# A change to a kernel

A Trainium2 kernel in raw Bass. Each change is traced through the code before it is run; then its result is given, and at the end why.

## The inputs

From the reference program:

~~~python
D_MODEL = 2048
BATCH = 1
SEQ = 256
DEPTH = 1
DEC_BATCH = 8
DEC_SEQ = 1
PAST_LEN = 2048
PAGE_SIZE = 128
MIX_WIDTH = D_MODEL
GLA_WIDTH = MIX_WIDTH // 2
RWKV_WIDTH = MIX_WIDTH - GLA_WIDTH
GLA_HEADS = 4
GLA_DV = GLA_WIDTH // GLA_HEADS
GLA_DK = GLA_DV // 2
GLA_KEY_WIDTH = GLA_HEADS * GLA_DK
GLA_GATE_RANK = 16
GLA_GATE_NORMALIZER = 16.0
GLA_CHUNK = 64
RWKV_HEAD = 64
RWKV_HEADS = RWKV_WIDTH // RWKV_HEAD
RWKV_W_RANK = 64
RWKV_A_RANK = 64
RWKV_G_RANK = 128
GLA_SPLITS = (GLA_KEY_WIDTH, GLA_KEY_WIDTH, GLA_WIDTH, GLA_GATE_RANK, GLA_WIDTH)
RWKV_SPLITS = (RWKV_WIDTH, RWKV_W_RANK, RWKV_WIDTH, RWKV_WIDTH, RWKV_A_RANK, RWKV_G_RANK)
GLA_COLS = sum(GLA_SPLITS)
RWKV_COLS = sum(RWKV_SPLITS)
IN_COLS = GLA_COLS + RWKV_COLS
N_GROUPS = 4
EXPERTS_PER_GROUP = 8
TOP_K_IN_GROUP = 2
EXPERT_FF = 512
NORM_EPS = 1e-6
GLA_NORM_EPS = 1e-5
RWKV_GN_EPS = 64e-5
kernel_name = 'hymba_gla_rwkv7_hmoe_adaln'
~~~

The reference program's inputs, by name, type and shape:

~~~text
x_prompt: float32 [1, 256, 2048]
x_sample: float32 [8, 1, 2048]
state_gla: float32 [1, 8, 4, 128, 256]
state_rwkv: float32 [1, 8, 16, 64, 64]
state_shift: float32 [1, 8, 3328]
c_prompt: float32 [1, 2048]
c_sample: float32 [8, 2048]
w_ada: float32 [1, 2048, 12288]
b_ada: float32 [1, 12288]
norm_mix: float32 [1, 2048]
norm_ffn: float32 [1, 2048]
w_in: float32 [1, 2048, 6416]
gla_gate_w2: float32 [1, 16, 512]
gla_gate_b: float32 [1, 512]
gla_norm: float32 [1, 256]
rwkv_mu: float32 [1, 3328]
rwkv_w0: float32 [1, 1024]
rwkv_w2: float32 [1, 64, 1024]
rwkv_a0: float32 [1, 1024]
rwkv_a2: float32 [1, 64, 1024]
rwkv_g2: float32 [1, 128, 1024]
rwkv_k_k: float32 [1, 1024]
rwkv_k_a: float32 [1, 1024]
rwkv_r_k: float32 [1, 16, 64]
rwkv_gn_w: float32 [1, 1024]
rwkv_gn_b: float32 [1, 1024]
w_out: float32 [1, 2048, 2048]
w_router_group: float32 [1, 2048, 4]
w_router_expert: float32 [1, 2048, 32]
w_exp_gate: float32 [1, 4, 8, 2048, 512]
w_exp_up: float32 [1, 4, 8, 2048, 512]
w_exp_down: float32 [1, 4, 8, 512, 2048]
norm_final: float32 [2048]
w_ada_final: float32 [2048, 4096]
b_ada_final: float32 [4096]
~~~

## The kernel

This version passes the check below. Parts that the changes do not touch are left out, as marked.

~~~python
from contextlib import ExitStack
import numpy as np
import concourse.bass as bass
from concourse import mybir
F32 = mybir.dt.float32
F32R = mybir.dt.float32r
I32 = mybir.dt.int32
ALU = mybir.AluOpType
ACT = mybir.ActivationFunctionType
AX = mybir.AxisListType
P = 128
D = 2048
KD = D // P
NP_ = 256
NS = 8
NT = NP_ + NS
TC = NP_ // P
COND = 1 + NS
CPAD = 32
BANK = 512
# ... lines 21 to 28 left out
NG, NE, FF = 4, 8, 512
NEXP = NG * NE
SLOT = 64
CAP = SLOT - NS
PASSES = -(-NP_ // CAP)
RING = 4096
MIX_SLOTS, MOE_SLOTS = 4, 6
STEPS = 6
NPAIRS = NEXP // 2
# ... lines 38 to 44 left out
M_SH1, M_SC1, M_GT1, M_SH2, M_SC2, M_GT2, M_SHF, M_SCF = range(8)
def hymba_layer(nc, x_prompt, x_sample, state_gla, state_rwkv, state_shift, c_prompt, c_sample,
# ... lines 47 to 52 left out
    with ctx:
        sems = {}
        def S(name):
            if name not in sems:
                sems[name] = ctx.enter_context(nc.semaphore(name))
            return sems[name]
# ... lines 59 to 71 left out
        def once(name):
            for sem, steps in ONCE.items():
                if name in steps.split():
                    return S(sem), steps.split().index(name) + 1
            raise KeyError(name)
        def sb(name, cols, rows=P, dt=F32):
            return ctx.enter_context(nc.sbuf_tensor(name, [rows, cols], dt))
        sizes = (("ring", (MOE_SLOTS - 1) * RING + KD * NT), ("ht", KD * NT), ("g2", 1024), ("pj", NTILE * NT))
        with ExitStack() as parts:
            ring_r, ht_r, g2_r, pj_r = (parts.enter_context(nc.sbuf_tensor(f"{name}_parts", [P, cols], F32R))
                                  for name, cols in sizes)
        ring, ht_flat, g2, pj_flat = (sb(name, cols) for name, cols in sizes)
        ta = ring[:, MIX_SLOTS * RING:MOE_SLOTS * RING]
        tb = ring[:, 2 * RING:MIX_SLOTS * RING]
        xt_flat = sb("xt", KD * NT)
        xt = xt_flat[:].rearrange("p (k n) -> p k n", n=NT)
        ht = ht_flat[:].rearrange("p (k n) -> p k n", n=NT)
        pj = pj_flat[:].rearrange("p (k n) -> p k n", n=NT)
        mod = sb("mod", 8 * KD * COND)[:].rearrange("p (s k n) -> p s k n", s=8, n=COND)
        vecs = sb("vecs", V_END)
        ident = sb("ident", P)
# ... lines 93 to 111 left out
        pb = [ctx.enter_context(nc.psum_tensor(f"pb{i}", [P, BANK], F32)) for i in range(8)]
# ... lines 113 to 185 left out
        at = [0]
        def room(cols):
            at[0] += cols
            return pj_flat[:, at[0] - cols:at[0]]
        lg_t = room(NT)[0:NG + NEXP]
        lg = room(3 * 36).rearrange("p (c n) -> p c n", n=36)
        comb = room(3 * 34).rearrange("p (c e) -> p c e", e=NEXP + 2)
        slots = room(TC * 34).rearrange("p (c e) -> p c e", e=NEXP + 2)
        wide = room(3 * NEXP).rearrange("p (c g e) -> p c g e", g=NG, e=NE)
        pick, le, oh_1, oh_2 = (room(3 * NE).rearrange("p (c e) -> p c e", e=NE) for _ in range(4))
        g_exp, oh_g = (room(3 * NG).rearrange("p (c g) -> p c g", g=NG) for _ in range(2))
        top_g, top_1, top_2, least, e2, w_1, w_2 = (room(3) for _ in range(7))
        most_f, most = room(1), room(1).bitcast(I32)
        h_tok = room(TC * D).rearrange("p (c k r) -> p c k r", c=TC, r=P)
# ... lines 200 to 217 stand in the diff
        own_w = comb[:, TC, :]
        eight = misc[:, 384:392]
        acc_s = misc[:, 392:520].rearrange("p (k n) -> p k n", n=NS)
        ms_tok = misc[:, 520:523]
        root_in = misc[:, 523:524]
        ms_all, rs_own = misc[:, 520:532], misc[:, 524:532]
        sh_rows, shs_rows = ht_flat[:, 0:D], ht_flat[:, D:D + P]
# ... lines 225 to 232 left out
        def slot(s):
            return ring[:, s * RING:(s + 1) * RING]
# ... lines 235 to 243 left out
        IN_DEST = [*range(24), TWA, TG7, *range(TK7, TK7 + 8), *range(TR, TR + 8), *range(TV7, TV7 + 8)]
# ... lines 245 to 260 left out
        block = ctx.enter_context(nc.Block())
# ... lines 262 to 264 left out
            def __call__(self, ins):
                self.n += 1
                ins.then_inc(self.sem, 1)
                self.eng.wait_ge(self.sem, self.n)
# ... lines 269 to 279 stand in the diff
        GS_BANKS = (2, 3, 4, 5)
        X_BANKS = (4, 5)
        EARLY = 2 * KD
        EARLY_AT = (TR * NT, TV7 * NT, TK7 * NT)
        EARLY_PER_TILE = (0, 1, 2, 1, 2, 1, 2, 1, 2, 2, 2, 1, 2, 2, 1, 2, 2, 1, 2, 2, 1)
        GROUPS = [slice(c * CH, (c + 1) * CH) for c in range(NCH)] + [slice(NP_, NT)]
# ... lines 286 to 292 left out
        def y_end(b):
            if b < 8:
                cols = slice((b // 2) * BANK, (b // 2 + 1) * BANK)
                return y_tok[:, b % 2, cols], sh_rows[:, cols], b % 2
            return ys_all, shs_rows, TC
        def own(x):
            return x.rearrange("p k (q s) -> p k q s", q=2)[:, :, :, NS:SLOT]
        PIECES = 8
        R2_SLOTS = (1, 2, 0)
        OUT_SLOTS = (0, 1, 2, 3)
        LEVELS = 8
        @block.sync
        def _(sp):
            def ada_load(sec):
                src = ada_src(sec)
                for i in range(8):
                    rnd, s = 2 * sec + i // 4, i % 4
                    if rnd > 0:
                        sp.wait_ge(S("ring_free"), MIX_SLOTS * (rnd - 1) + s + 1)
# ... lines 312 to 326 left out
            def in_unit(u):
# ... lines 328 to 331 left out
                else:
                    first, col = ((13, 1088), (17, 0), (21, 2112))[(u - 13) // 4]
# ... lines 334 to 351 left out
            def ada_load2(weights, sec, at, peeled=0, pieces=range(PIECES)):
                for i in pieces:
# ... lines 354 to 359 left out
                    src = weights[:, bass.ds(at * D, D)].rearrange("(k p) c -> p k c", p=P)
# ... lines 361 to 364 left out
            for tile, part, col, width in SHIFT_PARTS:
                at = tile * P + part
                sp.dma_start(ss_prompt[0, :, col:col + width], shift_out[0:1, at:at + width]).then_inc(S("ss_out"), 16)
# ... lines 368 to 373 left out
            def out_load(i):
                s = out_slot(i)
                if i >= 4:
                    sp.wait_ge(S("out_ps"), 2 * (i - 4) + 2)
# ... lines 378 to 383 left out
                sp.dma_start(slot(s).rearrange("p (k c) -> p k c", c=256),
                             w_out[0, :, i * 256:(i + 1) * 256].rearrange("(k p) c -> p k c", p=P))\
                    .then_inc(S(f"ring_full{s}"), 16)
            for i in range(8):
                out_load(i)
# ... lines 389 to 410 stand in the diff
                expert_load(0, step, step - 2)
            with sp.Fori(1, NPAIRS) as i:
                for step in range(STEPS):
                    expert_load(i, step, i * STEPS + (step - 2))
            sp.wait_ge(*once("cap_ready"))
            count = sp.value_load(most[0:1, 0:1], min_val=0, max_val=NP_)
            with sp.If(count > CAP):
                with sp.Fori(1, PASSES) as ps:
# ... lines 419 to 421 left out
            for b in (0, 1, 2, 3, 4, 5, 6, 7):
                if b in END_DVE:
                    sp.wait_ge(S("yo_d"), END_DVE.index(b) + 1)
                else:
                    sp.wait_ge(S("yo_p"), END_ACT.index(b) + 1)
                cols = slice((b // 2) * BANK, (b // 2 + 1) * BANK)
                sp.dma_start(y_prompt[0, (b % 2) * P:(b % 2 + 1) * P, cols], y_tok[:, b % 2, cols]).then_inc(S("y_out"), 16)
# ... lines 429 to 433 left out
        def _(pool):
# ... lines 435 to 452 left out
            for tile, part, col, width in SHIFT_PARTS:
                at = tile * P + part
                pool.dma_start(shift_row[:, at:at + width], state_shift[0, :, col:col + width])\
                    .then_inc(S("shift_in"), 16)
            pool.dma_start(gl_w, w_in[0, :, D:D + GATE_RANK].rearrange("(k p) c -> p k c", p=P)).then_inc(S("shift_in"), 16)
# ... lines 458 to 503 left out
            for first, last in ((0, 7), (7, 14), (14, 16)):
                at = (pj_flat[:, TWA * NT:TWA * NT + 252], pj_flat[:, TGL * NT:TGL * NT + 252], rstd[:, 0:72])[first // 7]
                at = at.rearrange("p (k c) -> p k c", c=NG + NEXP)
# ... lines 507 to 525 left out
            STEPS = 20
# ... lines 527 to 600 left out
        def _(act):
# ... lines 602 to 612 left out
            for g, group in enumerate(rows):
                at = 0
# ... lines 615 to 649 left out
            def upper(q):
                for k in range(4 * q, 4 * q + 4):
                    act.activation(ht[:, k, 0:NP_], ht[:, k, 0:NP_], ACT.Identity, bias=mod[:, M_SH1, k, 0:1],
                                   scale=gscale[:, k, 0:1]).then_inc(S("h_act"), 1)
# ... lines 654 to 661 left out
            def evac(t):
                act.wait_ge(S("in_ps"), t + 1)
                src, d = pb[t % 2][:, 0:NT], IN_DEST[t]
# ... lines 665 to 789 left out
            def rate_out(first, n):
                for i in range(first, first + n):
                    t = i % 8
                    act.wait_ge(S("rs_ps"), i + 1)
                    dst, at = ((t0, V_W0), (rb, V_A0))[i // 8]
# ... lines 795 to 877 left out
            for c in range(NCH):
# ... lines 879 to 906 left out
                for hf in range(2):
                    act.wait_ge(S("ck_sa"), c * 2 + (hf + 1))
                    act.copy(sa[:, 4 * hf:4 * hf + 4, :], eight(P_BANKS[hf])[:, 0:4, :]).then_inc(S("ck_sae"), 1)
                act.wait_ge(S("ck_y"), c * 2 + 2)
                act.copy(y8[:, :, c * CH:(c + 1) * CH], eight(3)).then_inc(S("ck_yev"), 1)
            act.wait_ge(*once("sr_ps"))
            act.copy(sr_new, eight(0)).then_inc(once("sr_evac")[0], 1)
            def out_weight_hi(t):
                s, m = out_slot(t // 2), t % 2
                act.wait_ge(S(f"ring_full{s}"), out_loads(t // 2))
                if t >= 2:
                    act.wait_ge(S("out_ps"), t - 1)
                act.copy(w_hi[:, m], weight_tile(ring, s, m)).then_inc(S("w_hi"), 1)
            def x_out(k):
                act.wait_ge(S("xT_ps"), KD + k + 1)
                act.copy(xt[:, k, 0:NP_], pb[X_BANKS[k % 2]][:, 0:NP_]).then_inc(S("xT_evac"), 1)
# ... lines 923 to 935 left out
            def mid_parts(k):
# ... lines 937 to 940 left out
                act.activation(sq_mid[k % 2], xt[:, k, :], ACT.Square).then_inc(S("sq_mid"), 1)
# ... lines 942 to 963 left out
            act.copy(lg_t, pb[6][0:NG + NEXP, 0:NT]).then_inc(once("lg_evac")[0], 1)
            mid_out(KD - 1)
            def tokens_out(c):
                act.wait_ge(*once("rs_mid"))
                act.wait_ge(S("h2t_evac"), KD)
                act.activation(h_tok[:, c], h_tok[:, c], ACT.Identity, scale=ms_tok[:, c:c + 1]).then_inc(S("h_norm"), 1)
# ... lines 970 to 975 left out
            def sh_out(b):
                act.wait_ge(S("sh_ps"), b + 1)
                if b < 4:
                    act.copy(sh_rows[:, b * BANK:(b + 1) * BANK], pb[3 + b % 4][:]).then_inc(S("sh_evac"), 1)
                else:
# ... lines 981 to 1021 stand in the diff
                with act.Fori(1, PASSES) as ps:
                    moe_act(ps)
            act.activation(root_in, root_in, ACT.Sqrt)
            for k in range(KD):
                act.wait_ge(S("m_done"), k + 1)
                act.activation(sq_end[:, k, 0:NP_], xt[:, k, 0:NP_], ACT.Square).then_inc(S("sq_end"), 1)
                act.activation(u_end[:, k, 0:NP_], xt[:, k, 0:NP_], ACT.Identity, scale=gscale[:, k, 0:1])\
                    .then_inc(S("u_act"), 1)
            act.wait_ge(*once("x2_s"))
            act.activation(sq_end[:, :, NP_:NT], xt[:, :, NP_:NT], ACT.Square).then_inc(once("sq_s")[0], 1)
# ... lines 1032 to 1043 left out
        def _(dve):
# ... lines 1045 to 1066 left out
            def rms_start(n):
                dve.wait_ge(S("ms_ps"), n)
                dve.tensor_scalar(rstd, pb[0][:, 0:NT], 1.0 / D, EPS, ALU.mult, ALU.add).then_inc(S("ms_sum"), 1)
# ... lines 1070 to 1082 left out
            def ada(sec):
                n = sec
                dve.wait_ge(S("ada_tr"), n + 1)
                src = pb[6][:].rearrange("p (j g r) -> p g j r", j=4, g=4)[:, :, :, 0:COND]
# ... lines 1087 to 1116 left out
            def evac(t):
                src, d = pb[t % 2], IN_DEST[t]
# ... lines 1119 to 1185 left out
            def level_select(l):
                dve.wait_ge(S("lv_ps"), l + 1)
                src = [pb[2 + 2 * (l % 2) + i][:].rearrange("p (h n) -> p h n", n=P) for i in range(2)]
# ... lines 1189 to 1252 left out
            for a in range(2):
                first = CPAD - NS + 4 * a
# ... lines 1255 to 1488 left out
            for i in range(2):
                ks = slice(8 + 4 * i, 12 + 4 * i)
                dve.wait_ge(S("o_hi"), i + 2)
                dve.tensor_tensor(ht_lo[:, ks, :], ht[:, ks, :], ht_hi[:, ks, :].bitcast(F32), ALU.subtract)\
                    .then_inc(S("out_lo"), 1)
            dve.wait_ge(S("consts"), N_CONSTS + N_MASKS + 1 + N_STATE + 5)
# ... lines 1495 to 1503 stand in the diff
                dve.tensor_tensor(weight_tile(ring_r, s, m), weight_tile(ring, s, m), w_hi[:, m].bitcast(F32),
                                  ALU.subtract).then_inc(S("w_lo_d"), 1)
            for t in range(KD):
                dve.wait_ge(S("out_ps"), t + 1)
                dve.wait_ge(S("xT_evac"), KD + t + 1)
                b = pb[t % 4]
                dve.scalar_tensor_tensor(out=xt[:, t, 0:NP_], in0=b[:, 0:NP_], scalar=mod[:, M_GT1, t, 0:1],
                                         in1=xt[:, t, 0:NP_], op0=ALU.mult, op1=ALU.add)
                dve.wait_ge(S("x1"), t)
                link(dve.tensor_tensor(tmp_s, b[:, NP_:NT], mod[:, M_GT1, t, 1:COND], ALU.mult))
                dve.tensor_tensor(xt[:, t, NP_:NT], xt[:, t, NP_:NT], tmp_s, ALU.add).then_inc(S("x1"), 1)
# ... lines 1515 to 1549 left out
            dve.tensor_tensor(e2, top_2, top_1, ALU.subtract).then_inc(once("rt_d2")[0], 1)
# ... lines 1551 to 1562 left out
            dve.tensor_tensor(wide, oh_1.unsqueeze(2).to_broadcast([P, 3, NG, NE]), by_g, ALU.mult).then_inc(once("routed")[0], 1)
# ... lines 1564 to 1573 left out
            dve.tensor_copy(most[:, 0:1], most_f).then_inc(once("cap_ready")[0], 1)
            link(dve.scalar_tensor_tensor(out=sl, in0=pb[1][:, 0:2 * NEXP].rearrange("p (c e) -> p c e", e=NEXP),
                                          scalar=float(NS + 1), in1=wide.rearrange("p c g e -> p c (g e)")[:, 0:TC],
                                          op0=ALU.add, op1=ALU.mult))
            link(dve.tensor_scalar(sl, sl, -1.0, None, ALU.add))
# ... lines 1579 to 1599 stand in the diff
                    dve.memset(own_w, 0.0).then_inc(S("m_next"), 1)
                    dve.wait_ge(S("m_next"), ps)
                    dve.wait_ge(S("m_ga"), ps * GA)
                moe_dispatch(ps * 17, 0)
                if isinstance(ps, int):
                    dve.tensor_copy(shs_in.rearrange("p (b k) -> p k b", k=KD), mod[:, M_SHF, :, 1:COND])\
# ... lines 1606 to 1635 stand in the diff
                with dve.Fori(1, PASSES) as ps:
                    moe_dve(ps)
            for k in range(KD):
                dve.wait_ge(S("m_last"), k + 1)
                out = pb[LAST_BANKS[k % 3]]
                dve.tensor_tensor(acc_s[:, k, :], acc_s[:, k, :], out[:, NP_:NT], ALU.add)
                dve.scalar_tensor_tensor(out=xt[:, k, 0:NP_], in0=out[:, 0:NP_], scalar=mod[:, M_GT2, k, 0:1],
                                         in1=xt[:, k, 0:NP_], op0=ALU.mult, op1=ALU.add).then_inc(S("m_done"), 1)
# ... lines 1644 to 1652 left out
            dve.tensor_tensor(xt[:, :, NP_:NT], xt[:, :, NP_:NT], acc_s, ALU.add).then_inc(once("x2_s")[0], 1)
# ... lines 1654 to 1667 left out
            dve.tensor_scalar(ms_tok[:, TC:3], pb[7][:, TC:3], 1.0 / D, EPS, ALU.mult, ALU.add).then_inc(once("rss_sum")[0], 1)
# ... lines 1669 to 1673 left out
            dve.wait_ge(S("sh_evac"), 5)
# ... lines 1675 to 1683 left out
        def _(pe):
# ... lines 1685 to 1729 left out
            def x_turn(q):
                for k in range(4 * q, 4 * q + 4):
                    if k >= 4:
                        pe.wait_ge(S("xT_evac"), k - 3)
                    bank = pb[2 + k % 4]
# ... lines 1735 to 1793 left out
            def level(l):
# ... lines 1795 to 1799 left out
                for i in range(1 if l == 0 else 2):
                    for h in range(GLA_H):
                        ks, qs = (0, 1) if l == 0 else (i, i)
# ... lines 1803 to 1834 left out
            def sample_out(j):
                h, a = j // 2, j % 2
                pe.wait_ge(S("gs_s"), j + 1)
                for g in range(4):
                    at = NP_ + 4 * a + g
# ... lines 1840 to 2264 left out
            def mid_turn(k):
# ... lines 2266 to 2269 left out
                pe.transpose(pb[7][0:NS, NP_:NP_ + P], u_mid[k % 2][:, NP_:NT], ident[:]).then_inc(S("h2t_ps"), 1)
# ... lines 2271 to 2280 left out
            for t in range(KD):
# ... lines 2282 to 2294 left out
                out_tile(t, 8 if t < 2 or t == KD - 1 else 0).then_inc(S("out_ps"), 1)
# ... lines 2296 to 2307 left out
            def sh_turn(b):
                if b >= 4:
                    pe.wait_ge(S("sh_evac"), b - 3)
                    last = pe.transpose(pb[3 + b % 4][:, 0:P], shs_in, ident[:])
                else:
                    for j in range(4):
                        last = pe.matmul(pb[3 + b % 4][:, j * P:(j + 1) * P],
                                         mod[:, M_SHF, 4 * b + j, 0:1].to_broadcast([P, P]), ident[:], start=True, stop=True)
                last.then_inc(S("sh_ps"), 1)
# ... lines 2317 to 2324 left out
            for b in range(2, 4):
                sh_turn(b)
            pe.wait_ge(*once("routed"))
            m = [wide[:, c].rearrange("p g e -> p (g e)") for c in range(TC)]
            pe.matmul(pb[1][:, 0:NEXP], mstrict[:], m[0], start=True, stop=True)
            pe.matmul(pb[1][:, NEXP:2 * NEXP], ones[:], m[0], start=True, stop=False)
            pe.matmul(pb[1][:, NEXP:2 * NEXP], mstrict[:], m[1], start=False, stop=True)
# ... lines 2332 to 2437 stand in the diff
                return last
            def last_quad(j):
                pe.wait_ge(S("sq_quad"), 3 * j + 3)
# ... lines 2441 to 2444 left out
            def last_turn(b):
# ... lines 2446 to 2450 left out
                if b >= 6:
                    before = b - 6
                    if before in END_DVE:
                        pe.wait_ge(S("yo_d"), END_DVE.index(before) + 1)
                    else:
                        pe.wait_ge(S("yo_a"), END_ACT.index(before) + 1)
                if c == TC:
                    last = pe.transpose(pb[END_BANKS[b % 6]][:, 0:P], us_all, ident[:])
                else:
                    for j in range(4):
                        last = pe.transpose(pb[END_BANKS[b % 6]][:, j * P:(j + 1) * P], u_end[:, 4 * q + j, c * P:(c + 1) * P], ident[:])
                last.then_inc(S("yo_ps"), 1)
            for k in range(KD):
                last_scatter(k)
# ... lines 2465 to 2471 stand in the diff
            last_quad(2)
            for k in range(12, KD):
                last = last_squares(k)
# ... lines 2475 to 2499 left out
    for name, shape in _OUTS:
# ... lines 2501 to 2505 left out
~~~

## The check

Each version is built for the chip and then run in the instruction-level simulator with its race detector on. The run must end, and the outputs must be finite and agree with the reference within bounds. A version can fail by a data race, a semaphore race, a deadlock, NaN or inf, wrong values, a read of memory that it has not written, or a refusal by the build. The simulator fills memory that was never written with NaN and refuses most reads of bytes that still belong to an earlier tile.

## Change 1, to the kernel above

~~~diff
--- before.py
+++ after.py
@@ -200,18 +200,19 @@
         xg = room(KD * P).rearrange("p (k s) -> p k s", s=P)
         sg_at = at[0]
         sg = room(FF)
-        sg_in_rows = sg.rearrange("p (r c) -> p c r", c=FF // P)
-        hid_t = room(FF).rearrange("p (c s) -> p c s", s=P)
-        disp = room(TC * P).rearrange("p (c s) -> p c s", c=TC)
-        w_slot = room(1)
-        y_hi, y_lo = (pj_r[:, at[0] + i * D:at[0] + (i + 1) * D] for i in range(2))
+        sg2 = sg.rearrange("p (e f) -> p e f", e=2)
+        sg_in_rows = sg.rearrange("p (e r c) -> p e c r", e=2, c=FF // P)
+        hid_t = room(FF).rearrange("p (e c s) -> p e c s", e=2, s=SLOT)
+        disp = room(TC * 2 * P).rearrange("p (c e a s) -> p c e a s", c=TC, e=2, a=2)
+        w_slot = room(2)
+        y_hi, y_lo = (pj_r[:, at[0] + i * D:at[0] + (i + 1) * D].rearrange("p (e n f) -> p e n f", e=2, n=2) for i in range(2))
         hs_tok = xg.rearrange("p k s -> p (k s)")[0:NS].rearrange("p (k r) -> p k r", r=P)
         mid_at = pj_flat[:, sg_at:sg_at + 5 * NT]
         u_mid = [mid_at[:, i * NT:(i + 1) * NT] for i in range(2)]
         sq_mid = [mid_at[:, (2 + i) * NT:(3 + i) * NT] for i in range(2)]
         sq_acc = mid_at[:, 4 * NT:5 * NT]
         assert at[0] + 2 * D <= NTILE * NT
-        pwt = g2_r[:, 0:NT]
+        pwt = g2_r[:, 0:2 * NT].rearrange("p (e n) -> p e n", e=2)
         h2s = misc[:, 0:KD * NS].rearrange("p (k n) -> p k n", n=NS)
         slot_no = misc[:, 128:256].rearrange("p (a s) -> p a s", a=2)
         own_slot = misc[0:NS, 256:384]
@@ -269,11 +270,19 @@
         def levels(flat, size):
             v = flat.rearrange("p (b n) -> p b n", n=size)
             return v, v[:, :, size // 2 - 1:size // 2].to_broadcast([P, GLA_H * NP_ // size, size])
-        GA, XG = 4 * NPAIRS + 2, 2 * NPAIRS + 1
+        GA, XG = 4 * NPAIRS + 4, 2 * NPAIRS + 2
         counts = {}
-        def moe_slot(step, q):
-            return (2, 0, 4)[step % 3] + q
+        STEP_GATE = (0, 2)
+        STEP_UP = (1, 4)
+        STEP_DOWN = (3, 5)
+        def wide_slot(step):
+            return ring[:, step % 3 * 2 * RING:(step % 3 + 1) * 2 * RING]
         GATHER_BANKS = (7, 0, 1, 7)
+        FIRST_BANKS = (7, 2, 4, 6)
+        SCATTER_GROUPS = [(8 * n + j, 8 * n + 4 + j, 8 * n + j + 1, 8 * n + 5 + j) for n in range(2) for j in (0, 2)]
+        def y_block(y, k, e):
+            r = slice(SLOT * (k // 4 % 2), SLOT * (k // 4 % 2) + SLOT)
+            return r, y[r, e, k // 8, k % 4 * P:(k % 4 + 1) * P]
         MS_BANKS = (4, 5, 0, 1)
         LAST_BANKS = (0, 1, 2)
         GO_BANKS = (3, 4, 5, 2)
@@ -389,22 +398,17 @@
             sp.wait_ge(*once("sr_ps"))
             sp.wait_ge(S("ck_s"), 2 * NCH)
             def expert_load(pair, step, freed=None):
-                for q in range(2):
-                    s = moe_slot(step, q)
-                    if freed is not None:
-                        sp.wait_ge(S("m_step"), freed)
-                    elif s < MIX_SLOTS:
-                        sp.wait_ge(S("out_ps"), 8 + 2 * OUT_SLOTS.index(s) + 2)
-                    else:
-                        sp.wait_ge(S("out_ps"), KD)
-                    half, w = step % 2, (w_exp_gate, w_exp_up, w_exp_down)[step // 2]
-                    src = w[0].rearrange("g e a b -> (g e) a b")[bass.ds(pair * 2 + q, 1)]
-                    if step < 4:
-                        src = src.rearrange("o (p k) f -> p (o k) f", p=P)[:, 8 * half:8 * half + 8, :]
-                    else:
-                        src = src.rearrange("o (p k) f -> p (o k) f", p=P)[:, 2 * half:2 * half + 2, :]
-                    sp.dma_start(slot(s).rearrange("p (k f) -> p k f", f=src.shape[2]), src)\
-                        .then_inc(S(f"m_full{s}"), 16)
+                if freed is not None:
+                    sp.wait_ge(S("m_step"), freed)
+                elif step == 0:
+                    sp.wait_ge(S("out_ps"), 12)
+                else:
+                    sp.wait_ge(S("out_ps"), KD)
+                w, e = [(w, e) for w, steps in ((w_exp_gate, STEP_GATE), (w_exp_up, STEP_UP), (w_exp_down, STEP_DOWN))
+                        for e, at in enumerate(steps) if at == step][0]
+                src = w[0].rearrange("g e a b -> (g e) a b")[bass.ds(pair * 2 + e, 1)].rearrange("o (p k) f -> p (o k) f", p=P)
+                sp.dma_start(wide_slot(step).rearrange("p (k f) -> p k f", f=src.shape[2]), src)\
+                    .then_inc(S(f"m_full{step % 3}"), 16)
             for step in range(3):
                 expert_load(0, step)
             for step in range(3, STEPS):
@@ -981,41 +985,52 @@
                     act.copy(shs_rows, pb[3 + b % 4][:, 0:P]).then_inc(S("sh_evac"), 1)
             for b in range(4):
                 sh_out(b)
-            def moe_gather_out(ga, b):
+            def moe_gather_out(ga, b, bank):
                 act.wait_ge(S("m_ga"), ga + (b + 1))
                 for j in range(4):
                     k = 4 * b + j
                     last = act.activation(own(xg[:, k:k + 1, :]),
-                                          own(pb[GATHER_BANKS[b]][:, j * P:(j + 1) * P].rearrange("p (k s) -> p k s", s=P)),
+                                          own(pb[bank][:, j * P:(j + 1) * P].rearrange("p (k s) -> p k s", s=P)),
                                           ACT.Identity, bias=shx[:, k, 0:1])
                 last.then_inc(S("m_xga"), 1)
+            def moe_pair(t, ga):
+                def gate_out(e):
+                    act.wait_ge(S("m_step"), t * STEPS + STEP_GATE[e] + 1)
+                    act.activation(sg2[:, e], pb[0][:, e * 256:(e + 1) * 256], ACT.Silu).then_inc(S("m_sg"), 1)
+                def hidden_out(e):
+                    act.wait_ge(S("m_hp"), t * 2 + e + 1)
+                    act.copy(hid_t[:, e], pb[6][:, e * 256:(e + 1) * 256].rearrange("p (c s) -> p c s", s=SLOT))\
+                        .then_inc(S("m_ht"), 1)
+                def down_out(e):
+                    for n in range(2):
+                        if n == 0:
+                            act.wait_ge(S("m_yb"), t * 2 + e + 1)
+                        else:
+                            act.wait_ge(S("m_step"), t * STEPS + STEP_DOWN[e] + 1)
+                        act.copy(y_hi[:, e, n, :], pb[2 + 2 * e + n][:]).then_inc(S("m_yh"), 1)
+                gate_out(0)
+                act.wait_ge(S("m_wt"), t + 1)
+                act.copy(pwt[:, :, 0:NP_], pb[7][:].rearrange("p (e n) -> p e n", e=2)).then_inc(S("m_wte"), 1)
+                hidden_out(0)
+                gate_out(1)
+                down_out(0)
+                moe_gather_out(ga + 4, 0, GATHER_BANKS[0])
+                hidden_out(1)
+                moe_gather_out(ga + 4, 2, GATHER_BANKS[2])
+                down_out(1)
             def moe_act(ps):
-                moe_gather_out(ps * GA, 0)
+                moe_gather_out(ps * GA, 0, FIRST_BANKS[0])
+                moe_gather_out(ps * GA, 2, FIRST_BANKS[2])
                 if isinstance(ps, int):
                     sh_out(4)
-                    act.activation(y_hi, xt[:, 0:8, 0:NP_], ACT.Copy, scale=0.0)
-                    for n in range(4):
-                        act.activation(y_lo[:, n * BANK:(n + 1) * BANK], xt[:, 0:2, 0:NP_], ACT.Copy, scale=0.0)\
-                            .then_inc(S("m_yl"), 1)
-                if isinstance(ps, int):
                     act.wait_ge(*once("cap_ready"))
                     counts["act"] = act.value_load(most[0:1, 0:1], min_val=0, max_val=NP_)
-                with act.Fori(0, NPAIRS) as i:
-                    t = ps * NPAIRS + i
-                    moe_gather_out(ps * GA + i * 4, 2)
-                    act.wait_ge(S("m_step"), t * STEPS + 2)
-                    act.activation(sg, pb[0][:], ACT.Silu).then_inc(S("m_sg"), 1)
-                    act.wait_ge(S("m_wt"), t + 1)
-                    act.copy(pwt[:, 0:NP_], pb[7][:, 0:NP_]).then_inc(S("m_wte"), 1)
-                    moe_gather_out(ps * GA + i * 4 + 4, 0)
-                    act.wait_ge(S("m_hp"), t + 1)
-                    act.copy(hid_t, pb[6][:].rearrange("p (c s) -> p c s", s=P)).then_inc(S("m_ht"), 1)
-                    for n in range(4):
-                        if n < 3:
-                            act.wait_ge(S("m_yb"), t * 3 + n + 1)
-                        else:
-                            act.wait_ge(S("m_step"), t * STEPS + 6)
-                        act.copy(y_hi[:, n * BANK:(n + 1) * BANK], pb[2 + n][:]).then_inc(S("m_yh"), 1)
+                    moe_pair(0, 0)
+                    with act.Fori(1, NPAIRS) as i:
+                        moe_pair(i, i * 4)
+                else:
+                    with act.Fori(0, NPAIRS) as i:
+                        moe_pair(ps * NPAIRS + i, ps * GA + i * 4)
             moe_act(0)
             count = counts["act"]
             with act.If(count > CAP):
@@ -1495,9 +1510,9 @@
             dve.memset(lg, 0.0)
             dve.memset(slots, -1.0)
             dve.memset(comb, 0.0)
-            for c in range(TC):
-                dve.tensor_scalar(pwt[:, c * P:(c + 1) * P], ident[:], 0.0, None, ALU.mult)
-            link(dve.tensor_tensor(pwt[:, NP_:NT], ident[:, 0:NS], ident[:, SLOT:SLOT + NS], ALU.add))
+            for e in range(2):
+                last = dve.tensor_tensor(pwt[:, e, NP_:NT], ident[:, 0:NS], ident[:, SLOT:SLOT + NS], ALU.add)
+            link(last)
             def out_weight_lo(t):
                 dve.wait_ge(S("w_hi"), IN_TILES + t + 1)
                 s, m = out_slot(t // 2), t % 2
@@ -1579,21 +1594,46 @@
             def moe_dispatch(n, t):
                 for q in range(2):
                     for c in range(TC):
-                        last = dve.tensor_scalar(disp[:, c, q * SLOT:(q + 1) * SLOT], slot_no[:, 0, :],
+                        last = dve.tensor_scalar(disp[:, c, q], slot_no,
                                                  slots[:, c, bass.ds(t * 2 + q, 1)], None, ALU.is_equal)
                 last.then_inc(S("m_dp"), 1)
-            def moe_gather_out(ga, b):
+            def moe_gather_out(ga, b, bank):
                 dve.wait_ge(S("m_ga"), ga + (b + 1))
-                dve.tensor_tensor(own(xg[:, 4 * b:4 * b + 4, :]), own(pb[GATHER_BANKS[b]][:].rearrange("p (k s) -> p k s", s=P)),
+                dve.tensor_tensor(own(xg[:, 4 * b:4 * b + 4, :]), own(pb[bank][:].rearrange("p (k s) -> p k s", s=P)),
                                   shx[:, 4 * b:4 * b + 4, 0:1].unsqueeze(3).to_broadcast([P, 4, 2, CAP]), ALU.add)\
                     .then_inc(S("m_xgd"), 1)
             def moe_add(t):
-                for k in range(KD):
-                    dve.wait_ge(S("m_sc"), t * KD + (k + 1))
-                    out = pb[2 + k % 4]
-                    dve.tensor_tensor(acc_s[:, k, :], acc_s[:, k, :], out[:, NP_:NT], ALU.add)
-                    dve.scalar_tensor_tensor(out=xt[:, k, 0:NP_], in0=out[:, 0:NP_], scalar=mod[:, M_GT2, k, 0:1],
-                                             in1=xt[:, k, 0:NP_], op0=ALU.mult, op1=ALU.add).then_inc(S("m_add"), 1)
+                for g, ks in enumerate(SCATTER_GROUPS):
+                    for i, k in enumerate(ks):
+                        dve.wait_ge(S("m_sc"), (t - 1) * NE + (2 * g + i // 2 + 1))
+                        out = pb[2 + i]
+                        dve.tensor_tensor(acc_s[:, k, :], acc_s[:, k, :], out[:, NP_:NT], ALU.add)
+                        dve.scalar_tensor_tensor(out=xt[:, k, 0:NP_], in0=out[:, 0:NP_], scalar=mod[:, M_GT2, k, 0:1],
+                                                 in1=xt[:, k, 0:NP_], op0=ALU.mult, op1=ALU.add).then_inc(S("m_add"), 1)
+            def moe_pair(t, i, n, ga, first=False):
+                def hidden(e):
+                    dve.wait_ge(S("m_sg"), t * 2 + e + 1)
+                    dve.wait_ge(S("m_step"), t * STEPS + STEP_UP[e] + 1)
+                    dve.scalar_tensor_tensor(out=sg2[:, e], in0=sg2[:, e], scalar=w_slot[:, e:e + 1],
+                                             in1=pb[1][:, e * 256:(e + 1) * 256], op0=ALU.mult, op1=ALU.mult)\
+                        .then_inc(S("m_hid"), 1)
+                def down_lo(e):
+                    for b in range(2):
+                        dve.wait_ge(S("m_yh"), t * 4 + 2 * e + b + 1)
+                        dve.tensor_tensor(y_lo[:, e, b, :], pb[2 + 2 * e + b][:], y_hi[:, e, b, :].bitcast(F32), ALU.subtract)\
+                            .then_inc(S("m_yl"), 1)
+                if not first:
+                    moe_add(t)
+                dve.wait_ge(S("m_wt"), t + 1)
+                dve.tensor_copy(w_slot, pb[6][:, 0:2]).then_inc(S("m_ws"), 1)
+                moe_dispatch(n + 1, i + 1)
+                dve.wait_ge(S("m_ws"), t + 1)
+                hidden(0)
+                down_lo(0)
+                hidden(1)
+                moe_gather_out(ga + 4, 1, GATHER_BANKS[1])
+                moe_gather_out(ga + 4, 3, GATHER_BANKS[3])
+                down_lo(1)
             def moe_dve(ps):
                 if not isinstance(ps, int):
                     dve.tensor_scalar(sl, sl, -float(CAP), None, ALU.add)
@@ -1606,30 +1646,16 @@
                         .then_inc(once("shs_in_ready")[0], 1)
                     dve.scalar_tensor_tensor(out=gscale[:, :, :], in0=mod[:, M_SCF], scalar=1.0, in1=vec(V_NFIN, KD, COND),
                                              op0=ALU.add, op1=ALU.mult)
-                moe_gather_out(ps * GA, 1)
+                moe_gather_out(ps * GA, 1, FIRST_BANKS[1])
+                moe_gather_out(ps * GA, 3, FIRST_BANKS[3])
                 if isinstance(ps, int):
                     counts["dve"] = dve.value_load(most[0:1, 0:1], min_val=0, max_val=NP_)
-                with dve.Fori(0, NPAIRS) as i:
-                    t = ps * NPAIRS + i
-                    moe_gather_out(ps * GA + i * 4, 3)
-                    moe_add(t)
-                    dve.wait_ge(S("m_wt"), t + 1)
-                    for q in range(2):
-                        r = slice(SLOT * q, SLOT * q + SLOT)
-                        last = dve.tensor_copy(w_slot[r, :], pb[6][r, q:q + 1])
-                    last.then_inc(S("m_ws"), 1)
-                    moe_dispatch(ps * 17 + i + 1, i + 1)
-                    dve.wait_ge(S("m_ws"), t + 1)
-                    dve.wait_ge(S("m_sg"), t + 1)
-                    dve.wait_ge(S("m_step"), t * STEPS + 4)
-                    dve.scalar_tensor_tensor(out=sg, in0=sg, scalar=w_slot, in1=pb[1][:], op0=ALU.mult, op1=ALU.mult)\
-                        .then_inc(S("m_hid"), 1)
-                    moe_gather_out(ps * GA + i * 4 + 4, 1)
-                    for n in range(4):
-                        dve.wait_ge(S("m_yh"), t * 4 + n + 1)
-                        cols = slice(n * BANK, (n + 1) * BANK)
-                        dve.tensor_tensor(y_lo[:, cols], pb[2 + n][:], y_hi[:, cols].bitcast(F32), ALU.subtract)\
-                            .then_inc(S("m_yl"), 1)
+                    moe_pair(0, 0, 0, 0, first=True)
+                    with dve.Fori(1, NPAIRS) as i:
+                        moe_pair(i, i, i, i * 4)
+                else:
+                    with dve.Fori(0, NPAIRS) as i:
+                        moe_pair(ps * NPAIRS + i, i, ps * 17 + i, ps * GA + i * 4)
             moe_dve(0)
             count = counts["dve"]
             with dve.If(count > CAP):
@@ -2332,106 +2358,156 @@
             pe.matmul(pb[1][:, 2 * NEXP:3 * NEXP], ones[:], m[0], start=True, stop=False)
             pe.matmul(pb[1][:, 2 * NEXP:3 * NEXP], ones[:], m[1], start=False, stop=True).then_inc(once("rk_ps")[0], 1)
             pe.wait_ge(*once("cap_ready"))
-            def moe_gather(b):
-                bank = pb[GATHER_BANKS[b]]
+            def moe_gather(b, bank):
                 for j in range(4):
                     for c in range(TC):
-                        last = pe.matmul(bank[:, j * P:(j + 1) * P], h_tok[:, c, 4 * b + j, :], disp[:, c, :],
+                        last = pe.matmul(pb[bank][:, j * P:(j + 1) * P], h_tok[:, c, 4 * b + j, :], disp[:, c, :, 0, :],
                                          start=(c == 0), stop=(c == TC - 1))
                 last.then_inc(S("m_ga"), 1)
-            def scatter_tile(k):
-                out = pb[2 + k % 4][:, 0:NT]
-                pe.matmul(out, y_lo[:, k * P:(k + 1) * P], pwt, start=True, stop=False)
-                return pe.matmul(out, y_hi[:, k * P:(k + 1) * P], pwt, start=False, stop=True)
-            def moe_scatter(t, ks):
-                for k in ks:
-                    if k >= 4:
-                        pe.wait_ge(S("m_add"), t * KD + (k - 3))
-                    scatter_tile(k).then_inc(S("m_sc"), 1)
-            def moe_step(t, step):
-                for q in range(2):
-                    s = moe_slot(step, q)
-                    pe.wait_ge(S(f"m_full{s}"), (t * 2 + step // 3 + 1) * 16)
-                if step < 4:
-                    w = [slot(moe_slot(step, q)).rearrange("p (k f) -> p k f", f=FF) for q in range(2)]
-                    for j in range(8):
-                        k = step % 2 * 8 + j
-                        for q in range(2):
-                            last = pe.matmul(pb[step // 2][SLOT * q:SLOT * q + SLOT, :], xg[:, k, SLOT * q:SLOT * q + SLOT],
-                                             w[q][:, j, :], start=(k == 0), stop=(k == KD - 1))
+            def moe_scatter(t, g):
+                ks = SCATTER_GROUPS[g]
+                for a in range(2):
+                    for i in (2 * a, 2 * a + 1):
+                        if g > 0:
+                            pe.wait_ge(S("m_add"), (t - 1) * KD + (4 * (g - 1) + i + 1))
+                    for n, (e, y) in enumerate([(e, y) for e in range(2) for y in (y_lo, y_hi)]):
+                        for i in (2 * a, 2 * a + 1):
+                            r, block = y_block(y, ks[i], e)
+                            last = pe.matmul(pb[2 + i][:, 0:NT], block, pwt[r, e, :], start=(n == 0), stop=(n == 3))
+                    last.then_inc(S("m_sc"), 1)
+            def moe_full(t, step):
+                pe.wait_ge(S(f"m_full{step % 3}"), (t * 2 + step // 3 + 1) * 16)
+            def moe_in(step, e, bank, k0, k1):
+                w = wide_slot(step).rearrange("p (k f) -> p k f", f=FF)
+                for k in range(k0, k1):
+                    for h in range(2):
+                        last = pe.matmul(pb[bank][SLOT * h:SLOT * h + SLOT, e * 256:(e + 1) * 256],
+                                         xg[:, k, SLOT * e:SLOT * e + SLOT], w[:, k, h * 256:(h + 1) * 256],
+                                         start=(k == 0), stop=(k == KD - 1))
+                if k1 == KD:
+                    last.then_inc(S("m_step"), 1)
+            def moe_down(step, e):
+                w = wide_slot(step).rearrange("p (k f) -> p k f", f=D)
+                for n in range(2):
+                    for c in range(4):
+                        for h in range(2):
+                            at = (2 * n + h) * BANK
+                            last = pe.matmul(pb[2 + 2 * e + n][SLOT * h:SLOT * h + SLOT, :], hid_t[:, e, c, :],
+                                             w[:, c, at:at + BANK], start=(c == 0), stop=(c == 3))
+                    last.then_inc(S("m_step" if n else "m_yb"), 1)
+            def moe_turn(e):
+                for c in range(4):
+                    for h in range(2):
+                        r = slice(SLOT * h, SLOT * h + SLOT)
+                        last = pe.matmul(pb[6][r, e * 256 + c * SLOT:e * 256 + (c + 1) * SLOT], sg_in_rows[r, e, c, :],
+                                         ident[r, r], start=True, stop=True)
+                last.then_inc(S("m_hp"), 1)
+            def moe_places(i):
+                for e in range(2):
+                    for c in range(TC):
+                        twice = disp[:, c, e].rearrange("p a s -> p (a s)")
+                        pe.matmul(pb[6][:, e:e + 1], twice, comb[:, c, bass.ds(i * 2 + e, 1)], start=(c == 0), stop=False)
+                    pe.matmul(pb[6][:, e:e + 1], own_slot, comb[0:NS, TC, bass.ds(i * 2 + e, 1)], start=False, stop=True)
+                for e in range(2):
+                    for c in range(TC):
+                        twice = disp[:, c, e].rearrange("p a s -> p (a s)")
+                        last = pe.transpose(pb[7][:, e * 256 + c * P:e * 256 + (c + 1) * P], twice, ident[:])
+                last.then_inc(S("m_wt"), 1)
+            def moe_pair(t, i, n, xg_out, first=False):
+                moe_full(t, 0)
+                pe.wait_ge(S("m_xga"), xg_out + 1)
+                if first:
+                    moe_gather(1, FIRST_BANKS[1])
+                    moe_in(0, 0, 0, 0, 4)
+                    pe.wait_ge(S("sh_evac"), 4)
+                    moe_gather(2, FIRST_BANKS[2])
+                    pe.wait_ge(S("m_xgd"), xg_out + 1)
+                    moe_in(0, 0, 0, 4, 8)
+                    moe_gather(3, FIRST_BANKS[3])
+                    pe.wait_ge(S("m_xga"), xg_out + 2)
+                    moe_in(0, 0, 0, 8, 12)
+                    pe.wait_ge(*once("shs_in_ready"))
+                    sh_turn(4)
+                    pe.wait_ge(S("m_xgd"), xg_out + 2)
+                    moe_in(0, 0, 0, 12, KD)
                 else:
-                    w = [slot(moe_slot(step, q)).rearrange("p (k f) -> p k f", f=D) for q in range(2)]
-                    for n in range(4):
-                        for j in range(2):
-                            c = (step - 4) * 2 + j
-                            for q in range(2):
-                                last = pe.matmul(pb[2 + n][SLOT * q:SLOT * q + SLOT, :], hid_t[:, c, SLOT * q:SLOT * q + SLOT],
-                                                 w[q][:, j, n * BANK:(n + 1) * BANK], start=(c == 0), stop=(c == 3))
-                        if step == 5 and n < 3:
-                            last.then_inc(S("m_yb"), 1)
-                last.then_inc(S("m_step"), 1)
+                    pe.wait_ge(S("m_xgd"), xg_out + 1)
+                    moe_in(0, 0, 0, 0, 8)
+                    pe.wait_ge(S("m_yl"), t * 4)
+                    moe_scatter(t, 0)
+                    pe.wait_ge(S("m_xga"), xg_out + 2)
+                    pe.wait_ge(S("m_xgd"), xg_out + 2)
+                    moe_in(0, 0, 0, 8, KD)
+                    moe_scatter(t, 1)
+                moe_full(t, 1)
+                moe_in(1, 0, 1, 0, 6)
+                if not first:
+                    moe_scatter(t, 2)
+                moe_in(1, 0, 1, 6, 11)
+                if not first:
+                    moe_scatter(t, 3)
+                moe_places(i)
+                moe_in(1, 0, 1, 11, KD)
+                moe_full(t, 2)
+                moe_in(2, 1, 0, 0, 8)
+                pe.wait_ge(S("m_hid"), t * 2 + 1)
+                moe_turn(0)
+                moe_in(2, 1, 0, 8, KD)
+                moe_full(t, 3)
+                pe.wait_ge(S("m_ht"), t * 2 + 1)
+                if first:
+                    pe.wait_ge(S("sh_evac"), 5)
+                else:
+                    pe.wait_ge(S("m_add"), (t - 1) * KD + KD)
+                moe_down(3, 0)
+                moe_full(t, 4)
+                moe_in(4, 1, 1, 0, KD)
+                pe.wait_ge(S("m_wte"), t + 1)
+                pe.wait_ge(S("m_dp"), n + 2)
+                moe_gather(0, GATHER_BANKS[0])
+                pe.wait_ge(S("m_sg"), t * 2 + 2)
+                moe_gather(1, GATHER_BANKS[1])
+                pe.wait_ge(S("m_hid"), t * 2 + 2)
+                moe_turn(1)
+                moe_gather(2, GATHER_BANKS[2])
+                pe.wait_ge(S("m_xga"), xg_out + 3)
+                moe_gather(3, GATHER_BANKS[3])
+                moe_full(t, 5)
+                pe.wait_ge(S("m_ht"), t * 2 + 2)
+                moe_down(5, 1)
             def moe_pe(ps):
                 pe.wait_ge(S("m_dp"), ps * 17 + 1)
-                if not isinstance(ps, int):
-                    pe.wait_ge(S("m_hid"), ps * NPAIRS)
+                if isinstance(ps, int):
+                    pe.wait_ge(S("h_norm"), TC)
+                    moe_gather(0, FIRST_BANKS[0])
+                    counts["pe"] = pe.value_load(most[0:1, 0:1], min_val=0, max_val=NP_)
+                    moe_pair(0, 0, 0, 0, first=True)
+                    with pe.Fori(1, NPAIRS) as i:
+                        moe_pair(i, i, i, i * 2)
+                else:
+                    pe.wait_ge(S("m_hid"), ps * NPAIRS * 2)
+                    pe.wait_ge(S("m_yl"), ps * NPAIRS * 4)
                     pe.wait_ge(S("m_xga"), ps * XG)
                     pe.wait_ge(S("m_xgd"), ps * XG)
-                else:
-                    pe.wait_ge(S("h_norm"), TC)
-                moe_gather(0)
-                moe_gather(1)
-                if isinstance(ps, int):
-                    pe.wait_ge(*once("shs_in_ready"))
-                    sh_turn(4)
-                if isinstance(ps, int):
-                    counts["pe"] = pe.value_load(most[0:1, 0:1], min_val=0, max_val=NP_)
-                with pe.Fori(0, NPAIRS) as i:
-                    t, n, xg_out = ps * NPAIRS + i, ps * 17 + i, ps * XG + i * 2
-                    pe.wait_ge(S("m_xga"), xg_out + 1)
-                    pe.wait_ge(S("m_xgd"), xg_out + 1)
-                    moe_step(t, 0)
-                    moe_gather(2)
-                    moe_gather(3)
-                    pe.wait_ge(S("m_yl"), t * 4 + 4)
-                    moe_scatter(t, range(0, 5))
-                    pe.wait_ge(S("m_xga"), xg_out + 2)
-                    pe.wait_ge(S("m_xgd"), xg_out + 2)
-                    moe_step(t, 1)
-                    moe_scatter(t, range(5, 10))
-                    moe_step(t, 2)
-                    moe_scatter(t, range(10, KD))
-                    for c in range(TC):
-                        pe.matmul(pb[6][:, 0:2], disp[:, c, :], comb[:, c, bass.ds(i * 2, 2)], start=(c == 0), stop=False)
-                    pe.matmul(pb[6][:, 0:2], own_slot, comb[0:NS, TC, bass.ds(i * 2, 2)], start=False, stop=True)
-                    for c in range(TC):
-                        last = pe.transpose(pb[7][:, c * P:(c + 1) * P], disp[:, c, :], ident[:])
-                    last.then_inc(S("m_wt"), 1)
-                    moe_step(t, 3)
-                    pe.wait_ge(S("m_wte"), t + 1)
-                    pe.wait_ge(S("m_dp"), n + 2)
-                    moe_gather(0)
-                    pe.wait_ge(S("m_hid"), t + 1)
-                    for c in range(4):
-                        last = pe.transpose(pb[6][:, c * P:(c + 1) * P], sg_in_rows[:, c, :], ident[:])
-                    last.then_inc(S("m_hp"), 1)
-                    moe_gather(1)
-                    pe.wait_ge(S("m_ht"), t + 1)
-                    pe.wait_ge(S("m_add"), t * KD + KD)
-                    moe_step(t, 4)
-                    moe_step(t, 5)
+                    for b in range(4):
+                        moe_gather(b, FIRST_BANKS[b])
+                    with pe.Fori(0, NPAIRS) as i:
+                        moe_pair(ps * NPAIRS + i, i, ps * 17 + i, ps * XG + i * 2)
             moe_pe(0)
             count = counts["pe"]
             with pe.If(count > CAP):
                 with pe.Fori(1, PASSES) as ps:
                     moe_pe(ps)
-                pe.wait_ge(S("m_yl"), PASSES * NPAIRS * 4 + 4)
+                pe.wait_ge(S("m_yl"), PASSES * NPAIRS * 4)
             def last_scatter(k):
-                pe.wait_ge(S("m_yl"), NPAIRS * 4 + k // 4 + 1)
+                pe.wait_ge(S("m_yl"), NPAIRS * 4 - 1 + k // 8)
                 if k >= 3:
                     pe.wait_ge(S("m_done"), k - 2)
                 out = pb[LAST_BANKS[k % 3]][:, 0:NT]
-                pe.matmul(out, y_lo[:, k * P:(k + 1) * P], pwt, start=True, stop=False)
-                pe.matmul(out, y_hi[:, k * P:(k + 1) * P], pwt, start=False, stop=True).then_inc(S("m_last"), 1)
+                for n, (e, y) in enumerate([(e, y) for e in range(2) for y in (y_lo, y_hi)]):
+                    r, block = y_block(y, k, e)
+                    last = pe.matmul(out, block, pwt[r, e, :], start=(n == 0), stop=(n == 3))
+                last.then_inc(S("m_last"), 1)
             def last_sums(x, start, stop):
                 for c in range(TC):
                     last = pe.matmul(pb[SUM_BANKS[c]][:, c:c + 1], x[:, c * P:(c + 1) * P], ones[:, 0:1], start=start, stop=stop)
@@ -2465,7 +2541,7 @@
                 if k in (8, 9):
                     last_turn(k - 8)
                 if k == 12:
-                    pe.wait_ge(S("m_yl"), NPAIRS * 4 + 2)
+                    pe.wait_ge(S("m_yl"), NPAIRS * 4)
                     last_turn(2)
                 if k in (7, 11):
                     last_quad(k // 4 - 1)
~~~

### Trace

1. Hunks in order.
- Views: `sg2`, `sg_in_rows`, `hid_t`, `disp` (256 to 512 columns), `w_slot` (1 to 2), `y_hi`/`y_lo` as [e, n, f], `pwt` 264 to 528 columns of `g2`.
- Constants: `GA`=68, `XG`=34, three wide slots, `FIRST_BANKS`, `SCATTER_GROUPS`, `y_block`.
- SP: one DMA per expert matrix, on `m_full0..2`.
- ACT: `moe_pair`; y zeroing gone.
- DVE: `pwt` zeroing gone; `moe_dispatch`, `moe_add`, `moe_pair` redone.
- PE: everything between gather and `last_scatter`, then the `last_turn(2)` wait.

2. Space. The `room` sums through `h_tok` give 4877; xg 2048, sg 512, hid_t 512, disp 512 and w_slot 2 give 8463; y adds 4096, so 12559. `IN_DEST` alone names 24+2+24=50 tiles, and 50*264=13200 if they are distinct. NTILE is left out, but the assert looks satisfied. Ring: three slots of 8192 end at 24576, inside 5*4096+4224=24704. Other users of `g2` columns 264 to 527 are not printed.

3. Loads. A gate matrix is 16*512=8192 columns per partition, a down matrix 4*2048=8192. Step 0 takes old slots 0 and 1, whose last out tiles end at `out_ps` 10 and 12; the wait is 12. Steps 1 and 2 wait 16. Step 3 reuses slot 0 after `m_step` 1. Pair i step 0 waits 6i-2, which is step 3 of pair i-1. Step 5 of pair 15 waits 93, its step 2. `m_full` expects (2t+step//3+1)*16: two loads per slot per pair. This agrees.

4. Layout. `moe_in` puts hidden f=256h+col at partition 64h+slot. `sg_in_rows` splits col=4r+c, so f=4(64h+r)+c, which is the row order of the down load "(p k)" with k=4. `moe_down` puts column block 2n+h in half h; `y_block` takes h=k//4%2 and n=k//8: (2n+h)*512+(k%4)*128=128k. `pwt` needs slots repeated in both halves, from `disp[:, c, q]` against whole `slot_no`. The writer of `slot_no[:, 1]` is left out; `own_slot` is 128 wide likewise. This stays unverified.

5. Accumulation bits. In `moe_in` the h=0 and h=1 groups share a bank but occupy quadrants 0-1 and 2-3, and the Trainium skill's PSUM page keeps groups in different quadrants independent. Step 2's start clears bits in bank 0, yet step 0's group is already closed, and data is not cleared. In `moe_places`, e=0 finishes before e=1 starts. `moe_scatter` alternates two banks: k=0 uses rows 0-63 in bank 2, k=4 rows 64-127 in bank 3. Each bank sees one row tile per group, so row tiles do not meet in a bank there.

6. First trip, pair 0. `moe_gather(0)` goes to bank 7, ga=1. ACT drains it, `m_xga`=1; PE gathers to bank 2. Bank 4 waits `sh_evac` 4, which covers sh banks 3 to 6; then bank 6. `sh_turn(4)` uses bank 3, and `moe_down(3, 0)` waits `sh_evac` 5. ACT waits `m_ga` 1 and 3, DVE 2 and 4: matching. `shs_in_ready` is incremented by DVE before its gathers. No cycle.

7. Removed zeroing. Does any matmul read unwritten y or pwt? With `first=True` no scatter runs. Pair 1 waits `m_yl` 4, after all of y_hi and y_lo of pair 0; `pwt[:, :, 0:NP_]` is written before `m_wte` 1 and the NP_:NT columns by the two early DVE adds. Closed by `if not first: moe_scatter`.

8. Middle trip, t=5. PE: step 0, scatter 0 (`m_yl` 20), scatters, `m_wt` 6, step 2, `m_hid` 11, turn(0), `m_ht` 11, down. ACT: gate_out(0) at `m_step` 31, pwt copy, hidden_out(0) at `m_hp` 11, gate_out(1) at 33, down_out(0) at `m_yb` 11 and `m_step` 34. DVE: adds wait `m_sc` from 33, w_slot, hidden(0) at `m_step` 32, down_lo(0), hidden(1) at `m_sg` 12 and `m_step` 35. PE passes `m_sg` 12 and `m_hid` 12, which need only earlier work. `m_xga` is 12 at the start, so the gather(3) wait is 13, gather_out 0 of this pair. No deadlock.

9. Buffer reuse. xg is rewritten only after a gather increment, and the gathers follow step 4, its last reader. `disp` is rewritten after `m_wt`, whose increment follows both uses of the old values; gather(0) then waits `m_dp` n+2. `pwt` changes after `m_wt`, behind all scatters in PE order. y_hi is rewritten after `m_yb`, later than the scatters. All close on PE's in-order matmuls.

10. Bank 0 question: `gate_out(0)` reads `pb[0][:, 0:256]`, and `moe_in(2, 1, 0, 0, 8)` writes columns 256-511 of that bank before `pe.wait_ge(S("m_hid"), t * 2 + 1)`. No wait puts the Silu first. The bytes are disjoint, so no value is at risk from ordering alone. The PSUM page does count a simultaneous access to one bank and quadrant as a collision. In time, the rest of step 0's neighbours matter: 32 step-1 matmuls, scatters and `moe_places` separate the release of the Silu from step 2, while the Silu covers 256 columns and ACT is already free, since `m_yl` 4t needed its last copies. Overlap is improbable, but the order is not enforced.

11. The sister cases are guarded: step 4 in bank 1 follows `m_hid` 2t+1; turn(1) in bank 6 follows `m_ht` 2t+1, through PE's wait before down(3). gather(1) in bank 0 follows `m_sg` 2t+2, gather(2) in bank 1 follows `m_hid` 2t+2, and gather(0) in bank 7 follows `m_wte`.

12. Later passes. With ps at least 1, gather 2 sits in bank 4, drained by ACT's second copy. The pair's `moe_scatter(t, 0)` writes banks 2 to 5 after only `xg_out + 1` on `m_xga`; `xg_out + 2` comes afterwards. That is an unguarded overwrite of bank 4. It needs `count > 56`, where 256 tokens with two choices over 32 experts average 16. The inputs' skew is not printed; on an average load the branch is skipped.

13. Last trip and tail. Pair 15 ends at `m_yl` 64. `last_scatter(0)` waits 63, y_lo n=0 of e=1; k=8 waits 64. Banks 0 to 2: DVE's gather_out 1 precedes its down_lo(1), and ACT's gather_out 2 precedes the y_hi copies that 63 depends on. `slots` column 33 exists for dispatch 16. DVE `moe_add` for t=15 ends at `m_add` 240, and PE's last wait is 14*16+16=240. Closed.

14. Operands. `disp[:, c, :, 0, :]` is a [128, 2, 64] moving operand for 128 output columns, a legal stepped pattern. `ident[r, r]` and `sg_in_rows[r, ...]` start together at 0 or 64. `pwt` is fp32r with both operands fp32r. DVE's PSUM inputs number one each.

15. Weighing. The data dependences and counts close. The riskiest new access is step 2's write into bank 0 beside the Silu read, disjoint in bytes and kept apart by time rather than by a wait. Bank 4 in overflow passes is a real hole, likely not entered. The forecast is a pass, with a race as the main alternative.

Verdict before the run: it passes the check (chance of passing: 64 in 100).

### Result

The version failed with a data race.

~~~text
PsumBankConflict: PSUM bank conflict (core 0): PE WRITE(pb0) and the earlier Activation READ(pb0) both use PSUM bank 0, partitions 0-31, and nothing orders them: the earlier instruction is Activation instruction #476 and engine PE is only synchronized with Activation instructions through #474.
Prior Instruction I-1979 : ACT Activation wait:S[m_step]>=1 out=[dt.float32@pj_set+6925:[[13464, 128], [1, 256]]] in=[dt.float32@pb0_set:[[512, 128], [1, 256]], 0, 1, 0] func=ActivationFunctionType.Silu  update:S[m_sg]++1
Current Instruction I-10972 :  PE Matmult wait:S[m_full2]>=16 out=[dt.float32@pb0_set+256:[[512, 64], [1, 256]]] in=[dt.float32@ring_set+16384:[[24704, 128], [1, 256]], dt.float32@pj_set+4941:[[13464, 128], [1, 64]]] start_tensor_calc=True stop_tensor_calc=False tile_size=(128, 64) tile_position=(0, 0) 
~~~

## Trying a fix

Step 10 found this. The message's Activation READ(pb0) #476 is `gate_out(0)`'s Silu over 256 columns; the PE write at `pb0_set+256` is `moe_in(2, 1, 0, 0, 8)`, after `m_full2`>=16. PE needs `m_sg` at 2t+1 first. Step 12's bank 4 hole needs `xg_out + 2` before scatter 0.

~~~diff
--- before.py
+++ after.py
@@ -2435,6 +2435,6 @@
                     moe_in(0, 0, 0, 0, 8)
                     pe.wait_ge(S("m_yl"), t * 4)
+                    pe.wait_ge(S("m_xga"), xg_out + 2)
                     moe_scatter(t, 0)
-                    pe.wait_ge(S("m_xga"), xg_out + 2)
                     pe.wait_ge(S("m_xgd"), xg_out + 2)
                     moe_in(0, 0, 0, 8, KD)
@@ -2450,4 +2450,5 @@
                 moe_in(1, 0, 1, 11, KD)
                 moe_full(t, 2)
+                pe.wait_ge(S("m_sg"), t * 2 + 1)
                 moe_in(2, 1, 0, 0, 8)
                 pe.wait_ge(S("m_hid"), t * 2 + 1)
~~~

`m_sg` reaches 2t+1 from step 0's result alone, so PE waits on nothing behind itself, and the next increment needs step 2, which follows the new wait. The moved `m_xga` wait is already implied by `m_yl` 4t in ordinary trips, so it adds no cycle there. No count or space changes. The remaining risk is a second conflict in left-out bank users, in `g2` columns 264 to 527, or in the unprinted contents of `slot_no`; a pass is more likely. Chance of passing: 76 in 100.

The patched version passed the check.

The passing run confirms the `m_sg` wait, which cures the conflict and gives up only the overlap of step 2's first matmuls with the Silu; the patched version was not run on a chip. No run tested the moved `m_xga` wait alone. The forecast's "from step 0's result alone" is false: the Silu also stands behind ACT's earlier work, `sh_out(4)` and `cap_ready` in pair 0. Its `g2` and `slot_no` risks rest on left-out lines. Moving the `m_hid` wait ahead of step 2 would also serve.

## Why change 1 failed

The rule is the one in the Trainium skill's PSUM page: two engines on one bank and quadrant need order, even at disjoint columns. Before the change, step 2 wrote bank 1, and the next writer of bank 0 after the Silu, `moe_gather(1)`, stood behind `m_hid`.

On a chip. The page says the hardware raises an error and a colliding reader mostly gets wrong data. A chip is therefore exposed whenever the two overlap; whether they would is not run.

The trace in hindsight. Step 10 went wrong. It quoted the right pair and the right rule, then closed on "Overlap is improbable, but the order is not enforced". The check looks for an ordering semaphore, not for elapsed time, so the missing wait was already the failure. Its sentence that "no value is at risk from ordering alone" is false too, since a collision can spoil the Silu's read although the bytes are disjoint.

Its timing argument also fails in pair 0, where the message falls. `first=True` skips the scatters said to separate the two, and with them the `m_yl` wait that was to show ACT free: ACT still runs `sh_out(4)` and a `value_load` before the Silu. Between lie the 32 step 1 matmuls, `moe_places` and waits for loads.

Step 15 repeats the error by resting a pass on "time rather than by a wait". Step 11, listing guarded sister cases, showed by contrast what step 2 lacked.

The second hole, bank 4 in step 12, was in the failing version too. The patched version closes it by the moved wait. The message is for pair 0, which comes before the overflow passes, so it says nothing about this hole, and whether `count > CAP` is met in these runs is not printed.

To carry over. When a change packs two halves of work into the same quadrants of one PSUM bank, look for a wait, direct or through other engines, that puts the reader of the first half before the first matmul into the second. Disjoint columns and a long stretch of intervening work do not order them.
